# A change to a kernel

A Trainium2 kernel in raw Bass. Each change is traced through the code before it is run; then its result is given, and at the end why.

## The inputs

From the reference program:

~~~python
D_MODEL = 2048
BATCH = 1
SEQ = 256
DEPTH = 1
PLE_DIM = 256
ATTN_HEADS = 8
ATTN_HEAD_DIM = 128
ATTN_WIDTH = ATTN_HEADS * ATTN_HEAD_DIM
MOBA_BLOCK = 256
MOBA_TOPK = 3
MOBA_Q_BLOCK = 128
REL_BUCKETS = 32
REL_MAX_DISTANCE = 128
SSM_D_INNER = D_MODEL
SSM_HEAD_DIM = 64
SSM_HEADS = SSM_D_INNER // SSM_HEAD_DIM
SSM_GROUPS = 4
SSM_STATE = 128
SSM_CONV = 4
SSM_CHUNK = 256
SSM_CONV_DIM = SSM_D_INNER + 2 * SSM_GROUPS * SSM_STATE
SC_WIDTH = D_MODEL // 2
SC_CONV = 3
N_BRANCHES = 3
D_FF = 4 * D_MODEL
IN_PROJ_WIDTH = 3 * ATTN_WIDTH + SSM_D_INNER + SSM_CONV_DIM + SSM_HEADS + 3 * SC_WIDTH + N_BRANCHES * D_MODEL
NORM_EPS = 1e-6
NEG_INF = -1e30
kernel_name = "hybrid_moba_ssd_shortconv_trunk"
_drawn_inputs = setup_inputs
def setup_inputs(seed: int = 0) -> dict:
    key = jax.random.key(seed)
    ks = jax.random.split(key, 32)
    def w(k, fan_in, fan_out):
        return jax.random.normal(k, (DEPTH, fan_in, fan_out), jnp.float32) * fan_in ** -0.5
    def gain(k, width):
        return 1.0 + 0.05 * jax.random.normal(k, (DEPTH, width), jnp.float32)
    u = jax.random.uniform(ks[8], (DEPTH, SSM_HEADS), jnp.float32)
    dt0 = jnp.exp(u * (math.log(0.1) - math.log(0.001)) + math.log(0.001))
    return {
        "x": jax.random.normal(ks[0], (BATCH, SEQ, D_MODEL), jnp.float32),
        "p": jax.random.normal(ks[1], (DEPTH, BATCH, SEQ, PLE_DIM), jnp.float32),
        "rel_bias": 0.5 * jax.random.normal(ks[2], (REL_BUCKETS, ATTN_HEADS), jnp.float32),
        "g_mix_pre": gain(ks[3], D_MODEL),
        "w_in": w(ks[4], D_MODEL, IN_PROJ_WIDTH),
        "ssm_conv_w": jax.random.normal(ks[5], (DEPTH, SSM_CONV, SSM_CONV_DIM), jnp.float32) * SSM_CONV ** -0.5,
        "ssm_conv_b": 0.01 * jax.random.normal(ks[6], (DEPTH, SSM_CONV_DIM), jnp.float32),
        "ssm_dt_bias": dt0 + jnp.log(-jnp.expm1(-dt0)),
        "ssm_a_log": jnp.log(jax.random.uniform(ks[9], (DEPTH, SSM_HEADS), jnp.float32, 1.0, 16.0)),
        "ssm_d": 1.0 + 0.1 * jax.random.normal(ks[10], (DEPTH, SSM_HEADS), jnp.float32),
        "ssm_norm_g": gain(ks[11], SSM_D_INNER),
        "sc_conv_w": jax.random.normal(ks[12], (DEPTH, SC_CONV, SC_WIDTH), jnp.float32) * SC_CONV ** -0.5,
        "w_br_attn": w(ks[13], ATTN_WIDTH, D_MODEL),
        "w_br_ssm": w(ks[14], SSM_D_INNER, D_MODEL),
        "w_br_conv": w(ks[15], SC_WIDTH, D_MODEL),
        "w_out": w(ks[16], D_MODEL, D_MODEL),
        "g_mix_post": gain(ks[17], D_MODEL),
        "g_mlp_pre": gain(ks[18], D_MODEL),
        "w_mlp_up": w(ks[19], D_MODEL, D_FF),
        "w_mlp_down": w(ks[20], D_FF, D_MODEL),
        "g_mlp_post": gain(ks[21], D_MODEL),
        "g_ple_pre": gain(ks[22], D_MODEL),
        "w_ple_gate": w(ks[23], D_MODEL, D_MODEL),
        "w_ple_proj": w(ks[24], PLE_DIM, D_MODEL),
        "g_ple_post": gain(ks[25], D_MODEL),
    }
def setup_inputs(seed=0):
    import zlib
    import numpy as np
    out = dict(_drawn_inputs(seed))
    spreads = {}
    factors = {'ssm_conv_b': 8.0, 'g_ple_pre': 5.77}
    for name, (base, spread) in spreads.items():
        noise = np.random.default_rng([zlib.crc32(name.encode()), seed]).standard_normal(out[name].shape)
        drawn = base * np.exp(spread * noise) if base else spread * noise
        out[name] = __import__('jax').numpy.asarray(drawn.astype(out[name].dtype))
    for name, factor in factors.items():
        out[name] = (out[name] * factor).astype(out[name].dtype)
    return out
~~~

## The kernel

This version passes the check below. Parts that the changes do not touch are left out, as marked.

~~~python
from contextlib import ExitStack
import numpy as np
import concourse.bass as bass
from concourse import mybir
F32 = mybir.dt.float32
F32R = mybir.dt.float32r
ALU = mybir.AluOpType
ACT = mybir.ActivationFunctionType
AX = mybir.AxisListType
ds = bass.ds
P = 128
T = 256
D = 2048
DT = D // P
HEADS, BUCKETS = 8, 32
GROUPS, GROUP_HEADS, HEAD_DIM = 4, 8, 64
SSM_HEADS = GROUPS * GROUP_HEADS
EPS = 1e-6
MASKED = -1e30
CAUSAL = T + P
SLOTS = 4
# ... lines 22 to 47 left out
G_MIX_PRE, G_MLP_PRE, G_PLE_PRE, G_SSM, D_SKIP = (DT * i for i in range(5))
# ... lines 49 to 52 left out
def bucket_starts():
    n = np.arange(T)
    nf = np.maximum(n, 1).astype(np.float32)
    half = BUCKETS // 2
    large = half + (np.log(nf / np.float32(half)) / np.float32(np.log(128 / half))
                    * np.float32(BUCKETS - half)).astype(np.int32)
    bucket = np.where(n < half, n, np.minimum(large, BUCKETS - 1))
    return [int(np.searchsorted(bucket, b)) for b in range(BUCKETS)] + [T]
def build(nc, wstream, x_in, x_tok_in, p_in, consts_in, heads_in, rel_in, gains_in, out):
    bias_rows = nc.dram_tensor("bias_rows", [HEADS, P, CAUSAL], F32)
    decay_rows = nc.dram_tensor("decay_rows", [SSM_HEADS, T], F32)
    at = [(nc.sbuf_base + 63) // 64 * 64]
    def place(name, shape, dt=F32, where=None):
        size = 4 * int(np.prod(shape[1:]))
        if where is None:
            where = at[0]
            at[0] += (size + 31) // 32 * 32
        return nc.alloc_sbuf_tensor_at(name, shape, dt, offset=where)
# ... lines 71 to 75 left out
    whi = place("w_hi", [P, SLOTS, 1024], F32R)
    wlo = place("w_lo", [P, SLOTS, 1024], F32R)
# ... lines 78 to 84 left out
    bias = place("bias", [P, HEADS, T], where=w1)
    att = place("att", [P, CAUSAL], where=w1 + 8192)
    attT = place("att_T", [P, CAUSAL], where=w1 + 9728)
# ... lines 88 to 103 left out
    cb = place("cb", [P, GROUPS, CAUSAL], where=w3)
    a_rows = place("a_rows", [P, GROUP_HEADS, T], where=w3 + 6144)
# ... lines 106 to 108 left out
    decay = [place("decay0", [P, 4, CAUSAL], where=t0), place("decay1", [P, 4, CAUSAL], where=w2 + 24576)]
# ... lines 110 to 112 left out
    mask = place("mask", [P, CAUSAL], where=t0 + 18432)
    dt_tok = place("dt_tok", [P, 2, SSM_HEADS], where=t0 + 19968)
    a_tok = place("a_tok", [P, 2, SSM_HEADS], where=t0 + 20224)
# ... lines 116 to 128 left out
    bias_row = place("bias_row", [HEADS, CAUSAL], where=w3 + 1024)
# ... lines 130 to 155 left out
    with ctx:
        def sem(name):
            return ctx.enter_context(nc.semaphore(name))
        ps = ctx.enter_context(nc.psum_tensor("ps", [P, 8, 512], F32))
        pair = [ps[:, 2 * g:2 * g + 2, :] for g in range(2)]
        bank = [ps[:, i, :] for i in range(8)]
# ... lines 162 to 165 left out
        p_loaded, consts_loaded, gain_loaded = sem("p_loaded"), sem("consts_loaded"), sem("gain_loaded")
        x_hi, x_lo, v_copied, v_staged = sem("x_hi"), sem("x_lo"), sem("v_copied"), sem("v_staged")
        col_var, col_std, col_inverse = sem("col_var"), sem("col_std"), sem("col_inverse")
        heads_loaded, rel_loaded = sem("heads_loaded"), sem("rel_loaded")
        made, ident_made, mask_made = sem("made"), sem("ident_made"), sem("mask_made")
        bias_filled, bias_stored, bias_loaded = sem("bias_filled"), sem("bias_stored"), sem("bias_loaded")
        x_squared, x_sq_added, x_summed = sem("x_squared"), sem("x_sq_added"), sem("x_summed")
        var_ready, std_ready, rs_ready = sem("var_ready"), sem("std_ready"), sem("rs_ready")
        normed, normed_hi, normed_lo = sem("normed"), sem("normed_hi"), sem("normed_lo")
        x_tok_loaded, mix_gain_loaded, gains_loaded = (
            sem("x_tok_loaded"), sem("mix_gain_loaded"), sem("gains_loaded"))
        post_squared, post_gained, post_added, post_var, post_std, post_inverse = (
            sem("post_squared"), sem("post_gained"), sem("post_added"), sem("post_var"), sem("post_std"),
            sem("post_inverse"))
        pre_squared, pre_added, pre_var, pre_std, pre_inverse = (
            sem("pre_squared"), sem("pre_added"), sem("pre_var"), sem("pre_std"), sem("pre_inverse"))
        x_new, turned, turned_hi, turned_lo = sem("x_new"), sem("turned"), sem("turned_hi"), sem("turned_lo")
        emb_copied = sem("emb_copied")
        head_staged, scores_done = sem("head_staged"), sem("scores_done")
        logits_ready, negmax_ready, exp_ready = sem("logits_ready"), sem("negmax_ready"), sem("exp_ready")
        denom_inv, probs_ready, probsT_done = sem("denom_inv"), sem("probs_ready"), sem("probsT_done")
        probsT_copied = sem("probsT_copied")
        pv_done, y_att_hi = sem("pv_done"), sem("y_att_hi")
        sc_product, sc_taps, sc_gated, sc_hi = sem("sc_product"), sem("sc_taps"), sem("sc_gated"), sem("sc_hi")
        gate_ready, branch_gated = sem("gate_ready"), sem("branch_gated")
        m_turned, m_hi, m_lo = sem("m_turned"), sem("m_hi"), sem("m_lo")
        dt_summed, bc_taps, bc_ready, cb_done, cb_masked = (
            sem("dt_summed"), sem("bc_taps"), sem("bc_ready"), sem("cb_done"), sem("cb_masked"))
# ... lines 194 to 200 stand in the diff
        group_squared, group_summed = sem("group_squared"), sem("group_summed")
        group_var, group_std_ready, group_rs = sem("group_var"), sem("group_std_ready"), sem("group_rs")
        y_normed, y_ssm_hi, y_ssm_lo = sem("y_normed"), sem("y_ssm_hi"), sem("y_ssm_lo")
        p_hi, p_split = sem("p_hi"), sem("p_split")
        up_summed, hidden_hi = sem("up_summed"), sem("hidden_hi")
        ple_gate, emb_scaled, ple_gated, ple_squared, ple_gained = (
            sem("ple_gate"), sem("emb_scaled"), sem("ple_gated"), sem("ple_squared"), sem("ple_gained"))
        ple_added, ple_var, ple_std, ple_inverse = (
            sem("ple_added"), sem("ple_var"), sem("ple_std"), sem("ple_inverse"))
        out_ready, out_stored = sem("out_ready"), sem("out_stored")
        block = ctx.enter_context(nc.Block())
        def two(tensor, i):
            return tensor[:, ds(2 * i, 2)]
        BRANCHES = 8
        NORM_AT = (10, 12, 14, 15)
        UP_COPIES = BLOCK0["gm"] - BRANCHES
        gate = ev.rearrange("p a b t -> p (a b t)").rearrange("p (k n) -> p k n", k=2)
        def m_bank(j, odd):
            return bank[4 + j % 2 * 2 + odd].rearrange("p (a t) -> p a t", a=2)
        NEXT = ("mlp", "ple")
        def turned_tile(kt):
            return bank[4 + kt // 4 % 2 * 2 + kt % 2][:, kt // 2 % 2 * T:kt // 2 % 2 * T + T]
        OUT_PARTS = ((0, 0, 1024), (0, 1024, 1024), (1, 0, 1024), (1, 1024, 512), (1, 1536, 512))
        @block.sync
        def _(sp):
            def load_x(i):
                sp.dma_start(xT[:, 4 * i:4 * i + 4, :], x_in[:, 4 * i:4 * i + 4, :]).then_inc(x_loaded[i], 16)
# ... lines 228 to 237 left out
            with sp.Fori(1, UNITS // SLOTS) as it:
                for s in range(SLOTS):
                    sp.wait_ge(lo_ready, it * SLOTS + (s + 1 - SLOTS))
                    sp.dma_start(raw[:, s, :], wstream[ds(it * SLOTS + s, 1)]
# ... lines 242 to 250 left out
        def _(act):
            def split_hi(e, c):
# ... lines 253 to 256 left out
                act.activation(whi[:, s, :], raw[:, s, :], ACT.Copy).then_inc(hi_ready, 1)
# ... lines 258 to 272 left out
            def split_x(j):
                act.wait_ge(x_loaded[j], 16)
                for kt in range(4 * j, 4 * j + 4):
                    act.activation(act0[:, kt, 0, :], xT[:, kt, :], ACT.Copy,
                                   scale=consts[:, G_MIX_PRE + kt:G_MIX_PRE + kt + 1]).then_inc(x_hi, 1)
# ... lines 278 to 280 left out
            def copy_v(b):
# ... lines 282 to 284 left out
                for t in range(2):
                    i = act.activation(v_tok[:, t, 512 * b:512 * b + 512], pair[b][:, t, :], ACT.Copy,
                                       scale=rs_col[:, t:t + 1])
# ... lines 288 to 330 left out
            with act.Fori(0, 8) as h:
                for c in range(8):
                    step(h * 8, U + c)
                    if c == 1:
                        act.wait_ge(negmax_ready, h + 1)
                        act.activation(att[:, 0:P], att[:, 0:P], ACT.Exp, bias=negmax[:, 0:1],
                                       accum_out=denom[:, 0:1])
                        act.activation(att[:, P:CAUSAL], att[:, P:CAUSAL], ACT.Exp, bias=negmax[:, 1:2],
                                       accum_out=denom[:, 1:2]).then_inc(exp_ready, 1)
                    if c == 6:
                        act.wait_ge(pv_done, h + 1)
                        act.activation(y_att[:, ds(h, 1), 0, :], bank[7][:, 0:T], ACT.Copy)\
# ... lines 343 to 347 left out
            step(0, U + 1)
            act.wait_ge(unit_done, U + 2)
            act.wait_ge(block_done, B - 1)
            act.activation(right[0:SSM_HEADS, B % 2, 0, :], bank[2 * (B % 2)][0:SSM_HEADS, T:2 * T],
                           ACT.Copy).then_inc(right_copied, 1)
            for name in ("ga", "gc"):
                U, B = UNIT0[name], BLOCK0[name]
                with act.Fori(0, 4) as it:
                    for c in range(12):
                        step(it * 12, U + c)
                        if c == 8:
                            sigmoid_gate(it * 12, U + 7, it, B)
                        if c == 7 and name == "ga":
                            act.wait_ge(sc_gated, it + 1)
                            act.activation(y_sc[:, ds(it * 2, 2), 0, :], conv[:, ds(it * 2 + 8, 2), :],
                                           ACT.Copy).then_inc(sc_hi, 1)
            U, B = UNIT0["xs"], BLOCK0["xs"]
            for c in range(8):
                step(0, U + c)
                if c == 0:
                    act.wait_ge(bc_taps, 16)
                    act.activation(bc[:, :, :], bc[:, :, :], ACT.Silu).then_inc(bc_ready, 1)
                if c == 1:
                    act.wait_ge(soft_dve, 1)
                    act.activation(s_exp[:, :], s_abs[:, :], ACT.Exp).then_inc(soft_act, 1)
                    act.activation(ah[:, :], head_consts[:, 1:2], ACT.Exp).then_inc(soft_act, 1)
                    act.wait_ge(soft_dve, 2)
                    act.activation(s_log[:, :], s_one[:, :], ACT.Ln).then_inc(soft_act, 1)
# ... lines 376 to 384 stand in the diff
            def group(g, first=False, last=False):
                for c in range(16):
# ... lines 387 to 397 stand in the diff
                        copy_right(g * 16, U + c, g * 4, B + c // 4)
                    if c == 6:
                        act.wait_ge(xs_taps, g * 4 + 4)
                        act.activation(xs[:, :, :], xs[:, :, :], ACT.Silu).then_inc(xs_ready, 1)
                    if c == 12:
                        act.wait_ge(block_done, g * 4 + (B + 2))
                        act.activation(z[:, :, :], z[:, :, :], ACT.Silu).then_inc(z_ready, 1)
                    if c == 15:
                        act.wait_ge(y_gated, g + 1)
                        act.activation(group_sq[:, :, :], z[:, :, :], ACT.Square).then_inc(group_squared, 1)
            group(0, first=True)
            with act.Fori(1, GROUPS - 1) as g:
                group(g)
            group(GROUPS - 1, last=True)
            U, B = UNIT0["gm"], BLOCK0["gm"]
            def split_merged(j):
                for odd in range(2):
                    act.wait_ge(m_turned, 2 * j + odd + 1)
                    act.activation(act3[:, 4 * j + odd:4 * j + odd + 3:2, 0, :], m_bank(j, odd), ACT.Copy)\
                       .then_inc(m_hi, 1)
            sigmoid_gate(0, U - 1, 0, B)
            for c in range(56):
                step(0, U + c)
                if c == 1:
                    group_std(GROUPS - 1)
                if c == 3:
                    group_hi(GROUPS - 1)
                if c % 16 == 12:
# ... lines 426 to 449 left out
            def turned_split(k, j, gain):
                for kt in range(4 * j, 4 * j + 4):
                    if kt % 4 < 2:
                        act.wait_ge(turned, 8 * k + 2 * j + kt % 2 + 1)
                    else:
                        act.wait_ge(turned_lo, 16 * k + kt - 1)
                    act.activation(act1[:, kt, 0, :], turned_tile(kt), ACT.Copy,
                                   scale=consts[:, gain + kt:gain + kt + 1]).then_inc(turned_hi, 1)
# ... lines 458 to 510 left out
            def gated(b):
# ... lines 512 to 514 left out
                for t in range(2):
                    act.activation(gate[:, t, :], pair[(B + b) % 2][:, t, :], ACT.Sigmoid,
                                   scale=pre_rs[:, t:t + 1]).then_inc(ple_gate, 1)
# ... lines 518 to 549 left out
        def _(dve):
            def split_lo(e, c):
                s = c % SLOTS
                dve.wait_ge(hi_ready, e + (c + 1))
                dve.tensor_tensor(wlo[:, s, :], raw[:, s, :], whi[:, s, :], ALU.subtract)\
# ... lines 555 to 563 left out
            def column(i):
                return consts[:, ds(i, 1)]
            def norm_x(j):
# ... lines 567 to 575 left out
                for b in (2 * j, 2 * j + 1):
                    dve.wait_ge(normed_hi, b + 1)
                    dve.tensor_tensor(act1[:, 2 * b:2 * b + 2, 1, :], ev[:, b % 2],
                                      act1[:, 2 * b:2 * b + 2, 0, :], ALU.subtract).then_inc(normed_lo, 1)
            def rest_x(j):
                for kt in range(4 * j, 4 * j + 4):
                    dve.wait_ge(x_hi, kt + 1)
                    dve.scalar_tensor_tensor(act0[:, kt, 1, :], xT[:, kt, :],
                                             consts[:, G_MIX_PRE + kt:G_MIX_PRE + kt + 1], act0[:, kt, 0, :],
                                             ALU.mult, ALU.subtract).then_inc(x_lo, 1)
# ... lines 586 to 599 left out
            for c in range(16):
# ... lines 601 to 610 left out
                if c == 9:
                    dve.wait_ge(x_summed, 1)
                    dve.tensor_scalar(rs_col[:, :], bank[5][:, 0:2], 1.0 / D, EPS, ALU.mult, ALU.add)\
                       .then_inc(col_var, 1)
                    dve.tensor_scalar(rs[:, :], bank[4][:, 0:T], 1.0 / D, EPS, ALU.mult, ALU.add)\
# ... lines 616 to 630 left out
            with dve.Fori(1, 4) as it:
                for c in range(8):
                    step(it * 8, U + c)
                    if c % 4 == 3:
                        sum_to(qk[:, ds(it * 4 + 2 * (c // 4), 2), :], it * 2, B + c // 4, block_done)
# ... lines 636 to 638 left out
            with dve.Fori(0, 8) as h:
                for c in range(8):
                    step(h * 8, U + c)
                    if c == 0:
                        dve.wait_ge(scores_done, h + 1)
                        scale = float(P) ** -0.5
                        dve.scalar_tensor_tensor(att[:, 0:P], bank[4][:, 0:P], scale,
                                                 bias[:, ds(h, 1), P:T], ALU.mult, ALU.add)
                        dve.scalar_tensor_tensor(att[:, P:CAUSAL], bank[4][:, P:CAUSAL], scale,
                                                 bias[:, ds(h, 1), 0:T], ALU.mult, ALU.add)\
# ... lines 649 to 651 left out
                        dve.tensor_reduce(negmax[:, 1:2], att[:, P:CAUSAL], AX.X, ALU.max, negate=True)\
                           .then_inc(negmax_ready, 1)
                    if c == 2:
# ... lines 655 to 658 left out
                        dve.tensor_scalar(att[:, P:CAUSAL], att[:, P:CAUSAL], denom[:, 1:2], None, ALU.mult)\
                           .then_inc(probs_ready, 1)
                    if c == 4:
                        dve.wait_ge(probsT_done, h + 1)
                        dve.tensor_copy(attT[:, :], bank[6][:, 0:CAUSAL]).then_inc(probsT_copied, 1)
                    if c == 6:
                        dve.wait_ge(y_att_hi, h + 1)
                        dve.tensor_tensor(y_att[:, ds(h, 1), 1, :], bank[7][:, 0:T],
                                          y_att[:, ds(h, 1), 0, :], ALU.subtract)
                    if c % 4 == 3:
                        sum_to(conv[:, ds(h * 4 + 2 * (c // 4), 2), :], h * 2, B + c // 4, block_done)
# ... lines 670 to 674 left out
            dve.scalar_tensor_tensor(dt_raw[:, :], bank[2 * (B % 2)][0:SSM_HEADS, 0:T], head_consts[:, 0:1],
# ... lines 676 to 686 left out
            def sc_step(it, c):
                ch = conv[:, ds(it * 2, 2), :]
                y = conv[:, ds(it * 2 + 8, 2), :]
                def tap(k, shift):
                    for t in range(2):
                        w = column(it * 6 + (SC_W + 3 * t + k))
                        src = conv[:, ds(it * 2 + t, 1), 0:T - shift]
                        dst = conv[:, ds(it * 2 + (8 + t), 1), shift:T]
# ... lines 695 to 710 left out
                if c == 6:
                    dve.wait_ge(sc_taps, it * 3 + 3)
                    dve.tensor_tensor(y, y, conv[:, ds(it * 2 + 16, 2), :], ALU.mult).then_inc(sc_gated, 1)
                if c == 8:
                    dve.wait_ge(sc_hi, it + 1)
                    dve.tensor_tensor(y_sc[:, ds(it * 2, 2), 1, :], y, y_sc[:, ds(it * 2, 2), 0, :],
                                      ALU.subtract)
# ... lines 718 to 727 left out
            def bc_step(it, c):
# ... lines 729 to 733 left out
                for t in range(2):
                    conv4(lambda a, b: conv[:, ds(it * 2 + (24 + t), 1), a:b],
                          lambda a, b: bc[:, ds(it * 2 + t, 1), a:b], it * 2 + (16 + t), k,
                          bc_taps if t else None)
            for i, (name, side) in enumerate((("ga", sc_step), ("gc", bc_step))):
                U, B = UNIT0[name], BLOCK0[name]
                with dve.Fori(0, 4) as it:
                    for c in range(12):
                        step(it * 12, U + c)
                        side(it, c)
                        if c == 11:
                            gate_branch(it * 12, U + 11, it, 4 * i + 1, ds(it * 512, 512), first=i == 0)
            U, B = UNIT0["xs"], BLOCK0["xs"]
            for c in range(8):
# ... lines 748 to 755 left out
                    dve.tensor_scalar(s_dif[:, :], s_one[:, :], -1.0, None, ALU.add).then_inc(soft_dve, 1)
                    dve.wait_ge(soft_dve, 3)
                    dve.tensor_scalar(s_a[:, :], s_dif[:, :], 0.0, None, ALU.is_equal).then_inc(soft_dve, 1)
                    dve.wait_ge(soft_dve, 4)
                    dve.tensor_tensor(s_dif[:, :], s_dif[:, :], s_a[:, :], ALU.add).then_inc(soft_dve, 1)
                    dve.wait_ge(soft_act, 3)
                    dve.tensor_tensor(s_log[:, :], s_log[:, :], s_a[:, :], ALU.add).then_inc(soft_dve, 1)
                    dve.wait_ge(soft_dve, 6)
                    dve.reciprocal(s_dif[:, :], s_dif[:, :]).then_inc(soft_dve, 1)
                    dve.tensor_tensor(s_log[:, :], s_log[:, :], s_exp[:, :], ALU.mult).then_inc(soft_dve, 1)
                    dve.wait_ge(soft_dve, 8)
                    dve.tensor_tensor(s_log[:, :], s_log[:, :], s_dif[:, :], ALU.mult).then_inc(soft_dve, 1)
                    dve.wait_ge(soft_dve, 9)
                    dve.scalar_tensor_tensor(dtv[:, :], dt_raw[:, :], 0.0, s_log[:, :], ALU.max, ALU.add)\
                       .then_inc(soft_dve, 1)
                    dve.memset(s_one[:, :], 1.0).then_inc(soft_dve, 1)
                    dve.wait_ge(soft_dve, 11)
                    dve.tensor_scalar(s_a[:, :], dtv[:, :], ah[:, 0:1], -1.0, ALU.mult, ALU.mult)\
                       .then_inc(soft_dve, 1)
                    dve.wait_ge(soft_dve, 12)
                    dve.tensor_tensor_scan(a_cum[:, :], s_one[:, :], s_a[:, :], 0.0, ALU.mult, ALU.add)\
                       .then_inc(a_ready, 1)
                if c == 3:
                    dve.wait_ge(mask_made, 3)
                    for g in range(GROUPS):
                        dve.wait_ge(cb_done, g + 1)
                        dve.tensor_tensor(cb[:, g, :], bank[4 + g][:, 0:CAUSAL], mask[:, :], ALU.mult)\
                           .then_inc(cb_masked, 1)
# ... lines 784 to 808 stand in the diff
                    conv4(lambda a, b: ev[:, t // 2, t % 2, a:b], lambda a, b: xs[:, t, a:b],
                          g * 4 + t, k, xs_taps if t == 3 else None)
            def group_variance(g):
                dve.wait_ge(group_summed, g + 1)
                dve.tensor_scalar(rg[:, :], bank[4][:, 0:T], 1.0 / 512, EPS, ALU.mult, ALU.add)\
                   .then_inc(group_var, 1)
            def group_norm(g):
                dve.wait_ge(group_std_ready, g + 1)
                dve.reciprocal(rg[:, :], rg[:, :]).then_inc(group_rs, 1)
                dve.wait_ge(group_rs, g + 1)
                for t in range(4):
                    ins = dve.scalar_tensor_tensor(z[:, t, :], z[:, t, :], column(g * 4 + (G_SSM + t)),
                                                   rg[:, :], ALU.mult, ALU.mult)
                ins.then_inc(y_normed, 1)
            def group_lo(g):
                dve.wait_ge(y_ssm_hi, g + 1)
                dve.tensor_tensor(act2[:, ds(g * 4, 4), 1, :], z[:, :, :], act2[:, ds(g * 4, 4), 0, :],
                                  ALU.subtract).then_inc(y_ssm_lo, 1)
            def group(g, first=False, last=False):
                for c in range(16):
                    step(g * 16, U + c)
                    if c == 0:
                        dve.wait_ge(block_done, g * 4 + B)
                        dve.wait_ge(lo_ready, g * 16 + (U + 1 + LEAD))
                        taps(g, 3)
                    if c == 1:
                        dve.wait_ge(xs_taps, g * 4 + 1)
                        taps(g, 2)
                        if not first:
                            group_variance(g - 1)
                    if c == 2 and not first:
                        group_norm(g - 1)
                    if c == 3:
                        if first:
                            dve.wait_ge(lo_ready, U + c + 1 + LEAD)
                        else:
                            group_lo(g - 1)
                            dve.wait_ge(y_ssm_lo, g)
                        sum_to(z[:, 0:2, :], g * 4, B, block_done, BRANCHES)
                    if c == 4:
                        dve.wait_ge(xs_taps, g * 4 + 2)
                        taps(g, 1)
                    if c == 5:
# ... lines 852 to 858 stand in the diff
                    if c == 9:
                        dve.wait_ge(xsT_done, g + 1)
                        for k in range(2):
                            ins = dve.tensor_tensor(
                                xdt[:, k, :].rearrange("p (h d) -> p h d", d=HEAD_DIM),
                                bank[4 + k].rearrange("p (h d) -> p h d", d=HEAD_DIM),
# ... lines 865 to 872 stand in the diff
                        dve.wait_ge(y_done, g * 2 + 2)
                        for t in range(4):
                            ins = dve.scalar_tensor_tensor(
                                xs[:, t, :], xs[:, t, :], column(g * 4 + (D_SKIP + t)),
                                bank[6 + t // 2][:, t % 2 * T:t % 2 * T + T], ALU.mult, ALU.add)
                        ins.then_inc(y_skipped, 1)
                        dve.wait_ge(y_skipped, g + 1)
                        dve.wait_ge(z_ready, g + 1)
                        dve.tensor_tensor(z[:, :, :], xs[:, :, :], z[:, :, :], ALU.mult).then_inc(y_gated, 1)
            group(0, first=True)
            with dve.Fori(1, GROUPS - 1) as g:
                group(g)
            group(GROUPS - 1, last=True)
            U, B = UNIT0["gm"], BLOCK0["gm"]
            def merged_rest(j):
                for odd in range(2):
                    dve.wait_ge(m_hi, 2 * j + odd + 1)
                    dst = act3[:, 4 * j + odd:4 * j + odd + 3:2]
                    dve.tensor_tensor(dst[:, :, 1, :], m_bank(j, odd), dst[:, :, 0, :], ALU.subtract)\
                       .then_inc(m_lo, 1)
            for c in range(56):
                step(0, U + c)
                if c == 1:
                    group_variance(GROUPS - 1)
                if c == 2:
                    group_norm(GROUPS - 1)
                if c == 3:
                    group_lo(GROUPS - 1)
# ... lines 901 to 906 left out
            dve.tensor_tensor(p_act[:, :, 1, :], pT[:, :, :], p_act[:, :, 0, :], ALU.subtract).then_inc(p_split, 1)
# ... lines 908 to 928 left out
            def turned_rest(k, j, gain):
                for kt in range(4 * j, 4 * j + 4):
                    dve.wait_ge(turned_hi, 16 * k + kt + 1)
                    dve.scalar_tensor_tensor(act1[:, kt, 1, :], turned_tile(kt),
                                             consts[:, gain + kt:gain + kt + 1], act1[:, kt, 0, :],
                                             ALU.mult, ALU.subtract).then_inc(turned_lo, 1)
# ... lines 935 to 971 left out
            def hidden(be, qe, b):
# ... lines 973 to 979 left out
                dve.tensor_tensor(act2[:, 2 * b:2 * b + 2, 1, :], ev[:, b % 2],
                                  act2[:, 2 * b:2 * b + 2, 0, :], ALU.subtract)
# ... lines 982 to 992 left out
            def post_gain(b, dst):
                n = slice(512 * b, 512 * b + 512)
                dve.wait_ge(block_done, BLOCK0["ple"] - 3 + b)
                dve.tensor_tensor(dst, y[:, :, n], gain_mlp[:, n].unsqueeze(1).to_broadcast([P, 2, 512]), ALU.mult)\
# ... lines 997 to 1064 left out
            for k, n0, n in OUT_PARTS:
                at_ = slice(n0, n0 + n)
                dve.scalar_tensor_tensor(x_tok[:, k, at_], emb_gain[:, k, at_], ple_rs[:, k:k + 1],
                                         x_tok[:, k, at_], ALU.mult, ALU.add).then_inc(out_ready, 1)
        @block.gpsimd
        def _(pool):
# ... lines 1071 to 1078 left out
            pool.memset(bias_row[:, T:CAUSAL], MASKED)
            starts = bucket_starts()
            for b in range(BUCKETS):
                first, end = T - starts[b + 1], T - starts[b]
                ins = pool.tensor_copy(bias_row[:, first:end], rel[:, b:b + 1].to_broadcast([HEADS, end - first]))
            ins.then_inc(bias_filled, 1)
# ... lines 1085 to 1093 left out
            for h in range(HEADS):
                pool.wait_ge(unit_done, 32 + h)
                shifted = bass.AP(tensor=bias_rows.ap().tensor, offset=h * P * CAUSAL + P - 1,
                                  ap=[[CAUSAL - 1, P], [1, T]])
                pool.dma_start(bias[:, h, :], shifted).then_inc(bias_loaded, 16)
            pool.wait_ge(block_done, BLOCK0["att"])
            pool.wait_ge(v_copied, 2)
            pool.tensor_copy(q_h[:, :], qk[:, 0, :]).then_inc(head_staged, 1)
            pool.tensor_copy(v_h[:, :, :], v_tok[:, :, 0:P]).then_inc(v_staged, 1)
            with pool.Fori(1, HEADS) as h:
                pool.wait_ge(scores_done, h)
                pool.tensor_copy(q_h[:, :], qk[:, ds(h, 1), :]).then_inc(head_staged, 1)
                pool.wait_ge(pv_done, h)
                pool.tensor_copy(v_h[:, :, :], v_tok[:, :, ds(h * P, P)]).then_inc(v_staged, 1)
            for i in range(4):
                pool.wait_ge(normed, 8)
                pool.wait_ge(unit_done, UNIT0["ga"] + 8 * i)
                n = slice(1024 * (i % 2), 1024 * (i % 2) + 1024)
                pool.dma_start(x_tok[:, i // 2, n], x_tok_in[:, i // 2, n]).then_inc(x_tok_loaded, 16)
            pool.wait_ge(block_done, BLOCK0["xs"])
            pool.memset(mask[:, :], 1.0).then_inc(mask_made, 1)
            pool.wait_ge(mask_made, 1)
            for first, n in ((0, T), (T, P)):
                pool.affine_select(out=mask[:, first:first + n], in_=mask[:, first:first + n],
                                   compare_op=ALU.is_ge, fill=0.0, base=0, pattern=[[1, n]],
                                   channel_multiplier=-1).then_inc(mask_made, 1)
            pool.wait_ge(a_ready, 1)
            pool.dma_start(decay_rows.ap(), a_cum[:, :]).then_inc(a_stored, 16)
            pool.wait_ge(a_stored, 16)
            rows = decay_rows.ap()
            def load_rows(first, half):
                pool.dma_start(a_rows[:, 4 * half:4 * half + 4, :],
                               rows[ds(first + 4 * half, 4), :].partition_broadcast(P))\
                    .then_inc(a_rows_loaded[half], 16)
            load_rows(0, 0)
# ... lines 1129 to 1135 stand in the diff
            for i, (tile, after) in enumerate(((gain_mlp, 16), (gain_ple, 24))):
                pool.wait_ge(unit_done, UNIT0["mlp"] + after)
                pool.dma_start(tile[:, :], gains_in[i + 1].partition_broadcast(P)).then_inc(gains_loaded, 16)
            pool.wait_ge(gains_loaded, 32)
            for b in range(4):
                n = slice(512 * b, 512 * b + 512)
                pool.wait_ge(unit_done, UNIT0["mlp"] + 40 if b < 2 else UNIT0["ple"] + 10)
                pool.wait_ge(emb_copied, b + 1)
                for k in range(2):
                    i = pool.tensor_tensor(emb_gain[:, k, n], emb[:, k, n], gain_ple[:, n], ALU.mult)
                i.then_inc(emb_scaled, 1)
        @block.tensor
        def _(pe):
            def products(e, c, act_of, kts, be, bc_, first, last, tiles=2, place=None, split=None):
                s, g = c % SLOTS, bc_ % 2
                place = place or (lambda i, t: i * 256 + t * P)
                if first and (bc_ >= 2 or not isinstance(be, int)):
                    pe.wait_ge(block_done, be + (bc_ - 1))
# ... lines 1154 to 1166 stand in the diff
                s = c % SLOTS
                pe.wait_ge(lo_ready, e + (c + 1))
                for i in range(2):
                    if split is not None:
                        pe.wait_ge(turned_lo, split + kt + i + 1)
                    if raw_x:
                        pe.wait_ge(x_lo, kt + i + 1)
                    for t in range(2):
                        out_ = into[:, t, :]
                        hi = acts[:, kt + i, 0, t * P:t * P + P]
                        lo = acts[:, kt + i, 1, t * P:t * P + P]
                        n = slice(512 * i, 512 * i + 512)
                        pe.matmul(out_, hi, whi[:, s, n], start=first and i == 0, stop=False)
                        pe.matmul(out_, hi, wlo[:, s, n], start=False, stop=False)
                        mm = pe.matmul(out_, lo, whi[:, s, n], start=False, stop=last and i == 1)
                mm.then_inc(unit_done, 1)
            def rows_block(e, c, acts, be, bc_):
                pe.wait_ge(block_done, be + (bc_ - 1))
                for j in range(8):
                    rows_unit(e, c + j, acts, 2 * j, pair[bc_ % 2], j == 0, j == 7)
            def unit(e, c, act_of, j, be, bc_, n=BLOCK, split=None):
                pe.wait_ge(lo_ready, e + (c + 1))
                products(e, c, act_of, range(4 * j, 4 * j + 4), be, bc_, j == 0, j == n - 1, split=split)\
                    .then_inc(unit_done, 1)
            def of(tensor):
                return lambda kt: tensor[:, kt]
            pe.wait_ge(made, 1)
            for i in range(24):
                pe.matmul(bank[6][:, 0:P], ones[:, :], ones[:, :], start=True, stop=True)
            for c in range(16):
                rows_unit(0, c, act0, 2 * (c % 8), pair[c // 8], c % 8 == 0, c % 8 == 7, raw_x=c < 8)
                if c == 8:
                    pe.wait_ge(x_sq_added, 8)
                    for t in range(2):
                        pe.matmul(bank[5][:, t:t + 1], x_sq[:, 0, t * P:t * P + P], ones[:, 0:1],
                                  start=True, stop=True)
                    pe.matmul(bank[4][:, 0:T], ones[:, :], x_sq[:, 0, 0:T], start=True, stop=True)\
# ... lines 1204 to 1216 left out
            with pe.Fori(0, 8) as h:
                for c in range(8):
                    unit(h * 8, U + c, of(act1), c % 4, h * 2, B + c // 4)
                    if c == 0:
                        pe.wait_ge(head_staged, h + 1)
                        pe.matmul(bank[4][:, 0:P], q_h[:, 0:P], qk[:, ds(h + 8, 1), 0:P].squeeze(1),
                                  start=True, stop=True)
                        pe.matmul(bank[4][:, P:CAUSAL], q_h[:, P:T], qk[:, ds(h + 8, 1), :].squeeze(1),
                                  start=True, stop=True).then_inc(scores_done, 1)
                    if c == 3:
                        pe.wait_ge(probs_ready, h + 1)
                        for k in range(3):
                            mm = pe.transpose(bank[6][:, k * P:k * P + P], att[:, k * P:k * P + P], ident[:, :])
                        mm.then_inc(probsT_done, 1)
                    if c == 5:
                        pe.wait_ge(v_staged, h + 1)
                        pe.wait_ge(probsT_copied, h + 1)
                        pe.matmul(bank[7][:, 0:T], v_h[:, 0, :], attT[:, 0:T], start=True, stop=False)
                        pe.matmul(bank[7][:, P:T], v_h[:, 1, :], attT[:, T:CAUSAL], start=False, stop=True)\
                          .then_inc(pv_done, 1)
            U, B = UNIT0["dt"], BLOCK0["dt"]
            for j in range(2):
                pe.wait_ge(lo_ready, U + j + 1)
                products(0, U + j, of(act1), range(8 * j, 8 * j + 8), 0, B, j == 0, j == 1, tiles=1,
# ... lines 1241 to 1259 left out
            for c in range(8):
                unit(0, U + c, of(act1), c % 4, 0, B + c // 4)
                if c == 2:
                    pe.wait_ge(bc_ready, 1)
                    for g in range(GROUPS):
                        pe.matmul(bank[4 + g][:, 0:T], bc[:, g, 0:P], bc[:, 4 + g, :], start=True, stop=True)
                        pe.matmul(bank[4 + g][:, T:CAUSAL], bc[:, g, P:T], bc[:, 4 + g, P:T],
                                  start=True, stop=True).then_inc(cb_done, 1)
                if c == 5:
                    pe.wait_ge(a_ready, 1)
                    pe.wait_ge(cb_masked, GROUPS)
                    for i, src in enumerate((dtv, a_cum)):
                        for k in range(2):
                            mm = pe.transpose(bank[4][:, 64 * i + 32 * k:64 * i + 32 * k + 32],
                                              src[:, k * P:k * P + P], ident[0:SSM_HEADS, 0:SSM_HEADS])
                    mm.then_inc(tok_done, 1)
            U, B = UNIT0["ssd"], BLOCK0["ssd"]
            pe.wait_ge(tok_copied, 1)
            def sum_group(g):
                pe.wait_ge(group_squared, g + 1)
                for t in range(4):
                    mm = pe.matmul(bank[4][:, 0:T], ones[:, :], group_sq[:, t, :], start=t == 0, stop=t == 3)
                mm.then_inc(group_summed, 1)
            def group(g, first=False, last=False):
                for c in range(16):
# ... lines 1285 to 1292 left out
                    if c == 8:
                        pe.wait_ge(xs_ready, g + 1)
                        for k in range(2):
                            for t in range(4):
                                mm = pe.transpose(bank[4 + k][:, t * P:t * P + P], xs[:, t, k * P:k * P + P],
                                                  ident[:, :])
                        mm.then_inc(xsT_done, 1)
                    if c in (11, 13):
                        half = c // 13
                        pe.wait_ge(xdt_ready, g + 1)
                        pe.wait_ge(mix_ready[half], g + 1)
                        for i in range(4):
                            h = 4 * half + i
                            y = bank[6 + half][HEAD_DIM * (i % 2):HEAD_DIM * (i % 2 + 1), i // 2 * T:i // 2 * T + T]
                            pe.matmul(y, xdt[:, 0, h * HEAD_DIM:(h + 1) * HEAD_DIM], decay[half][:, i, 0:T],
                                      start=True, stop=False)
                            mm = pe.matmul(y[:, P:T], xdt[:, 1, h * HEAD_DIM:(h + 1) * HEAD_DIM],
                                           decay[half][:, i, T:CAUSAL], start=False, stop=True)
                        mm.then_inc(y_done, 1)
# ... lines 1312 to 1315 left out
            def turn_merged(j):
# ... lines 1317 to 1319 left out
                for odd in range(2):
                    for a in range(2):
                        for t in range(2):
                            kt = 4 * j + 2 * a + odd
                            mm = pe.transpose(m_bank(j, odd)[:, a, t * P:t * P + P],
                                              merged[:, t, kt * P:kt * P + P], ident[:, :])
                    mm.then_inc(m_turned, 1)
# ... lines 1327 to 1353 left out
            def turn_chunk(k, j):
# ... lines 1355 to 1359 left out
                for odd in range(2):
                    for kt in (4 * j + odd, 4 * j + odd + 2):
                        for t in range(2):
                            mm = pe.transpose(turned_tile(kt)[:, t * P:t * P + P],
                                              x_tok[:, t, kt * P:kt * P + P], ident[:, :])
                    mm.then_inc(turned, 1)
# ... lines 1366 to 1417 left out
    first = blocks[:2].transpose(1, 0, 2, 3)
# ... lines 1419 to 1492 left out
~~~

## The check

Each version is built for the chip and then run in the instruction-level simulator with its race detector on. The run must end, and the outputs must be finite and agree with the reference within bounds. A version can fail by a data race, a semaphore race, a deadlock, NaN or inf, wrong values, a read of memory that it has not written, or a refusal by the build. The simulator fills memory that was never written with NaN and refuses most reads of bytes that still belong to an earlier tile.

## Change 1, to the kernel above

~~~diff
--- before.py
+++ after.py
@@ -194,7 +194,7 @@
         soft_dve, soft_act = sem("soft_dve"), sem("soft_act")
         a_ready, a_stored, tok_done, tok_copied = sem("a_ready"), sem("a_stored"), sem("tok_done"), sem("tok_copied")
         a_rows_loaded = [sem("a_rows_loaded0"), sem("a_rows_loaded1")]
-        seg_ready, decay_ready = sem("seg_ready"), sem("decay_ready")
+        decay_ready = [sem("decay_ready0"), sem("decay_ready1")]
         mix_ready = [sem("mix_ready0"), sem("mix_ready1")]
         xs_taps, xs_ready, xsT_done, xdt_ready = sem("xs_taps"), sem("xs_ready"), sem("xsT_done"), sem("xdt_ready")
         y_done, z_ready, y_skipped, y_gated = sem("y_done"), sem("z_ready"), sem("y_skipped"), sem("y_gated")
@@ -376,9 +376,21 @@
                 if c % 4 == 3:
                     copy_right(0, U + c, 0, B + c // 4)
             U, B = UNIT0["ssd"], BLOCK0["ssd"]
+            act.wait_ge(tok_copied, 1)
             def group_std(g):
                 act.wait_ge(group_var, g + 1)
                 act.activation(rg[:, :], rg[:, :], ACT.Sqrt).then_inc(group_std_ready, 1)
+            def decays(g, half, two_, first):
+                if two_ == 0:
+                    act.wait_ge(a_rows_loaded[half], g * 16 + 16)
+                    if not first:
+                        act.wait_ge(y_done, g * 2)
+                for i in (2 * two_, 2 * two_ + 1):
+                    h = 4 * half + i
+                    act.activation(decay[half][:, i, 0:T], a_rows[:, h, :], ACT.Exp,
+                                   bias=a_tok[:, 0, ds(g * 8 + h, 1)])
+                    act.activation(decay[half][:, i, T:CAUSAL], a_rows[:, h, P:T], ACT.Exp,
+                                   bias=a_tok[:, 1, ds(g * 8 + h, 1)]).then_inc(decay_ready[half], 1)
             def group_hi(g):
                 act.wait_ge(y_normed, g + 1)
                 act.activation(act2[:, ds(g * 4, 4), 0, :], z[:, :, :], ACT.Copy).then_inc(y_ssm_hi, 1)
@@ -387,11 +399,8 @@
                     step(g * 16, U + c)
                     if c == 1 and not first:
                         group_std(g - 1)
-                    if c in (7, 9):
-                        half = c // 9
-                        act.wait_ge(seg_ready, g * 2 + (half + 1))
-                        act.activation(decay[half][:, :, :], decay[half][:, :, :], ACT.Exp)\
-                           .then_inc(decay_ready, 1)
+                    if c in (2, 3, 4, 5):
+                        decays(g, c // 4, c % 2, first)
                     if c == 3 and not first:
                         group_hi(g - 1)
                     if c % 4 == 3 and not (last and c > 8):
@@ -784,25 +793,17 @@
                 if c == 6:
                     dve.wait_ge(tok_done, 1)
                     dve.tensor_copy(dt_tok[:, :, :], bank[4][:, 0:64].rearrange("p (k h) -> p k h", k=2))
-                    dve.tensor_copy(a_tok[:, :, :], bank[4][:, 64:128].rearrange("p (k h) -> p k h", k=2))\
+                    dve.tensor_scalar(a_tok[:, :, :], bank[4][:, 64:128].rearrange("p (k h) -> p k h", k=2), -1.0,
+                                      None, ALU.mult)\
                        .then_inc(tok_copied, 1)
                 if c % 4 == 3:
                     sum_to(ev[:, c // 4], 0, B + c // 4, block_done, BRANCHES)
             U, B = UNIT0["ssd"], BLOCK0["ssd"]
             dve.wait_ge(tok_copied, 1)
-            def segments(g, half):
-                dve.wait_ge(a_rows_loaded[half], g * 16 + 16)
-                for i in range(4):
-                    h = 4 * half + i
-                    dve.tensor_scalar(decay[half][:, i, 0:T], a_rows[:, h, :], a_tok[:, 0, ds(g * 8 + h, 1)],
-                                      0.0, ALU.subtract, ALU.min)
-                    ins = dve.tensor_scalar(decay[half][:, i, T:CAUSAL], a_rows[:, h, P:T],
-                                            a_tok[:, 1, ds(g * 8 + h, 1)], 0.0, ALU.subtract, ALU.min)
-                ins.then_inc(seg_ready, 1)
             def mix(g, half):
-                dve.wait_ge(decay_ready, g * 2 + (half + 1))
-                dve.tensor_tensor(decay[half][:, :, :], decay[half][:, :, :],
-                                  cb[:, ds(g, 1), :].to_broadcast([P, 4, CAUSAL]), ALU.mult)\
+                dve.wait_ge(decay_ready[half], g * 4 + 4)
+                dve.scalar_tensor_tensor(decay[half][:, :, :], decay[half][:, :, :], 1.0,
+                                         cb[:, ds(g, 1), :].to_broadcast([P, 4, CAUSAL]), ALU.min, ALU.mult)\
                    .then_inc(mix_ready[half], 1)
             def taps(g, k):
                 for t in range(4):
@@ -852,7 +853,7 @@
                         dve.wait_ge(xs_taps, g * 4 + 3)
                         taps(g, 0)
                     if c in (6, 8):
-                        segments(g, c // 8)
+                        mix(g, c // 8)
                     if c == 7:
                         dve.wait_ge(lo_ready, g * 16 + (U + c + 1 + LEAD))
                         sum_to(z[:, 2:4, :], g * 4, B + 1, block_done, BRANCHES)
@@ -865,8 +866,6 @@
                                 dt_tok[:, k, ds(g * 8, 8)].unsqueeze(2).to_broadcast([P, 8, HEAD_DIM]),
                                 ALU.mult)
                         ins.then_inc(xdt_ready, 1)
-                    if c in (10, 11):
-                        mix(g, c - 10)
                     if c in (11, 15) and not last:
                         sum_to(ev[:, c // 4 - 2], g * 4, B + c // 4, block_done, BRANCHES)
                     if c == 14:
@@ -1129,7 +1128,7 @@
             load_rows(0, 1)
             with pool.Fori(0, GROUPS - 1) as g:
                 for half in range(2):
-                    pool.wait_ge(seg_ready, g * 2 + (half + 1))
+                    pool.wait_ge(decay_ready[half], g * 4 + 4)
                     load_rows(g * 8 + 8, half)
             pool.wait_ge(unit_done, UNIT0["out"])
             pool.dma_start(gain_mix[:, :], gains_in[0].partition_broadcast(P)).then_inc(mix_gain_loaded, 16)
@@ -1154,13 +1153,14 @@
                 for i, kt in enumerate(kts):
                     if split is not None:
                         pe.wait_ge(turned_lo, split + kt + 1)
+                    a = act_of(kt)
                     for t in range(tiles):
                         at_ = place(i, t)
-                        out_ = bank[2 * g + t]
-                        a = act_of(kt)
-                        pe.matmul(out_, whi[:, s, at_:at_ + P], a.rearrange("p a t -> p (a t)"),
+                        pe.matmul(bank[2 * g + t], whi[:, s, at_:at_ + P], a.rearrange("p a t -> p (a t)"),
                                   start=first and i == 0, stop=False)
-                        mm = pe.matmul(out_[:, T:2 * T], wlo[:, s, at_:at_ + P], a[:, 0, :],
+                    for t in range(tiles):
+                        at_ = place(i, t)
+                        mm = pe.matmul(bank[2 * g + t][:, T:2 * T], wlo[:, s, at_:at_ + P], a[:, 0, :],
                                        start=False, stop=last and i == len(kts) - 1)
                 return mm
             def rows_unit(e, c, acts, kt, into, first, last, split=None, raw_x=False):
~~~

### Trace

1. The hunks in order:
 - `seg_ready` goes; `decay_ready` becomes two semaphores.
 - ScalarE waits on `tok_copied`. New `decays` reads `a_rows` and `a_tok` and writes `decay[half]`.
 - ScalarE calls `decays` at c = 2..5, replacing the whole-tile Exp at c = 7 and 9.
 - VectorE stores `a_tok` negated. `segments` goes. `mix` gains `ALU.min` with 1.0.
 - `mix` moves from c = 10, 11 to c = 6, 8.
 - The Pool reload waits on `decay_ready[half]`.
 - `products` on TensorE issues both full products before both `wlo` products.

2. Indices of `decays(g, c // 4, c % 2, first)`: c=2 gives half 0, two_ 0, i 0,1. c=3 gives half 0, two_ 1, i 2,3. c=4 and c=5 give half 1 with i 0,1 and 2,3. All eight heads are written, each as 256 plus 128 columns, which fills CAUSAL = 384. The waits with `two_ == 0` run at c=2 and c=4, before each half's first access.

3. Counts. Each head adds one to `decay_ready[half]`, so a group adds 4 per half. Group 0 ends at 4, group 2 at 12, group 3 at 16, matching `g * 4 + 4` in `mix`. The increment sits on the second activation of a head; ScalarE's queue is strict FIFO and the first activation is ahead of it. Could a later group satisfy a wait meant for this one? ScalarE in g+1 needs `a_rows_loaded[half]` at `16g + 32`, and Pool issues that load only after its own `decay_ready[half] >= g * 4 + 4`. It also needs `y_done >= 2g+2`, which lies behind both mixes. No early fill is possible.

4. Does the DMA overwrite `a_rows` while it is read? Pool waits for all four heads of the half, then `load_rows(g * 8 + 8, half)` writes only that half. `pool.Fori(0, GROUPS - 1)` runs g = 0, 1, 2, giving four loads per half with the initial ones: 64 = 3 * 16 + 16. Both ends match.

5. Does ScalarE overwrite `decay` under TensorE? In group 1 it waits `y_done >= 2`; TensorE adds one at c=11 and one at c=13 of group 0. For g=3 the value is 6. This covers both halves before c=2, and c=4 follows in order. The preceding write by `mix` is ordered through `mix_ready` and `y_done`.

6. Is there an alias hazard from writing `decay` earlier? In group 0 ScalarE waits `tok_copied`, which follows VectorE's earlier scratch work and TensorE's transposes of `dtv` and `a_cum`. The store of `a_cum` is ordered by `a_stored`, then `a_rows_loaded`. For later groups, `group_std(g - 1)` at c=1 waits `group_var`, itself after `group_summed`, so the `group_sq` reads are finished before c=2. The left-out lines hide the rest of the layout; no printed placement overlaps a live tile there.

7. Does the move create a cycle? ScalarE at group g c=2 waits on y work from g-1. At c=15 of g-1 it already waited `y_gated >= g`, which follows `y_done >= 2g`, so nothing new is awaited. VectorE c=6 needs ScalarE c=3, and VectorE c=8 needs ScalarE c=5. ScalarE's c=3 `group_hi` needs `y_normed` from VectorE c=2. TensorE takes the mixed tiles only at c=11 and 13. Within the printed waits the chain moves forward.

8. `mix` and `cb`: `cb` was written by VectorE at c=3 of `xs`, and VectorE's later wait on `tok_done` covers those writes, through TensorE's wait on `cb_masked`. The output is in place over the same elements. The scalar 1.0 is an immediate, and both tensors are SBUF. The ScalarE bias is a `[P, 1]` SBUF pointer, the operand form the Trainium skill's ScalarE page gives for bias. VectorE reads `bank[4]` once with one tensor input, also legal.

9. `products`: per bank the order is start on all 512 columns, then `wlo` on T:2T without start. Banks 2g and 2g+1 are separate, so the second start does not clear the first bank's bits. For `tiles=1` nothing changes. The returned `mm` is still the last one issued, and matmuls complete in program order. This hunk closes.

10. Values. The old code formed exp(min(a_row - a_tok, 0)). The new code forms exp(a_row - a_tok) first and clamps after. The sign is right: bias is -a_tok. Mathematically min(exp(d), 1) equals exp(min(d, 0)), so causal entries keep their value apart from rounding.

11. How large can d be where the query precedes the key? `s_a` is `dtv * ah * -1`, so `a_cum` falls with time. Take partition s = 127 and column t = 0 of the first block: d = the sum of dt * A over 127 tokens, positive. The same holds for the second diagonal block.

12. Numbers for that sum. `ssm_a_log` is log of uniform 1 to 16, so A reaches about 16. `dt_bias` near log(0.1) = -2.3 for the largest heads; the raw projection has spread about 1, so softplus averages near 0.15. A head with A = 12 and that dt gives 12 * 0.15 * 127 = 229. Even dt 0.08 with A = 10 gives 102. Fp32 exp overflows above about 88.7. With 32 heads spread over both ranges, several should cross it.

13. The result is +inf in `decay[half]` where the query precedes the key, written by the Exp activation at c=2 to 5. The old `ALU.min` with 0.0 prevented exactly this. Does inf reach TensorE? VectorE takes min(inf, 1.0) = 1.0, then multiplies by `cb`, whose masked entry is 0: result 0. So no NaN reaches y and the output would stay finite. The inf nevertheless stands in SBUF and is read by `mix`.

14. Weighing. Counts, write-after-read orders, progress and PSUM flags close on quoted lines. The remaining fault is numerical: the unclamped Exp makes inf on the way from these inputs on every schedule, though the following clamp hides it from the output. If intermediate non-finite values count, the first failure would be in group processing at the Exp. If only outputs count, the version should pass. The forecast leans narrowly to inf on the way.

Verdict before the run: it produces NaN or inf (chance of passing: 46 in 100).

### Result

The version produced NaN or inf.

~~~text
NonfiniteError: dt.float32@a_rows_75_set+1536:[[2048, 128], [1, 256]]_acted has 293 nonfinite elements, 0.8941650390625%
~~~

## Why change 1 failed

Another version passed the same check. Against the failing version (the hunks that bear on the fault; 2 others are left out):

~~~diff
--- before.py
+++ after.py
@@ -380,17 +381,21 @@
             def group_std(g):
                 act.wait_ge(group_var, g + 1)
                 act.activation(rg[:, :], rg[:, :], ACT.Sqrt).then_inc(group_std_ready, 1)
-            def decays(g, half, two_, first):
-                if two_ == 0:
+            def segments(g, half, two, first):
+                if two == 0:
                     act.wait_ge(a_rows_loaded[half], g * 16 + 16)
                     if not first:
                         act.wait_ge(y_done, g * 2)
-                for i in (2 * two_, 2 * two_ + 1):
+                for i in (2 * two, 2 * two + 1):
                     h = 4 * half + i
-                    act.activation(decay[half][:, i, 0:T], a_rows[:, h, :], ACT.Exp,
-                                   bias=a_tok[:, 0, ds(g * 8 + h, 1)])
-                    act.activation(decay[half][:, i, T:CAUSAL], a_rows[:, h, P:T], ACT.Exp,
-                                   bias=a_tok[:, 1, ds(g * 8 + h, 1)]).then_inc(decay_ready[half], 1)
+                    act.activation(decay[half][:, i, 0:T], a_rows[:, h, :], ACT.Relu,
+                                   bias=a_tok[:, 0, ds(g * 8 + h, 1)], scale=-1.0)
+                    act.activation(decay[half][:, i, T:CAUSAL], a_rows[:, h, P:T], ACT.Relu,
+                                   bias=a_tok[:, 1, ds(g * 8 + h, 1)], scale=-1.0).then_inc(seg_ready[half], 1)
+            def decay_exp(g, half):
+                act.wait_ge(seg_ready[half], g * 4 + 4)
+                act.activation(decay[half][:, :, :], decay[half][:, :, :], ACT.Exp, scale=-1.0)\
+                   .then_inc(decay_ready[half], 1)
             def group_hi(g):
                 act.wait_ge(y_normed, g + 1)
                 act.activation(act2[:, ds(g * 4, 4), 0, :], z[:, :, :], ACT.Copy).then_inc(y_ssm_hi, 1)
@@ -399,8 +404,12 @@
                     step(g * 16, U + c)
                     if c == 1 and not first:
                         group_std(g - 1)
-                    if c in (2, 3, 4, 5):
-                        decays(g, c // 4, c % 2, first)
+                    if c == 4:
+                        decay_exp(g, 0)
+                    if c in (1, 2, 4, 5):
+                        segments(g, c // 4, (c - 1) % 3, first)
+                    if c == 5:
+                        decay_exp(g, 1)
                     if c == 3 and not first:
                         group_hi(g - 1)
                     if c % 4 == 3 and not (last and c > 8):
@@ -793,17 +802,16 @@
                 if c == 6:
                     dve.wait_ge(tok_done, 1)
                     dve.tensor_copy(dt_tok[:, :, :], bank[4][:, 0:64].rearrange("p (k h) -> p k h", k=2))
-                    dve.tensor_scalar(a_tok[:, :, :], bank[4][:, 64:128].rearrange("p (k h) -> p k h", k=2), -1.0,
-                                      None, ALU.mult)\
+                    dve.tensor_copy(a_tok[:, :, :], bank[4][:, 64:128].rearrange("p (k h) -> p k h", k=2))\
                        .then_inc(tok_copied, 1)
                 if c % 4 == 3:
                     sum_to(ev[:, c // 4], 0, B + c // 4, block_done, BRANCHES)
             U, B = UNIT0["ssd"], BLOCK0["ssd"]
             dve.wait_ge(tok_copied, 1)
             def mix(g, half):
-                dve.wait_ge(decay_ready[half], g * 4 + 4)
-                dve.scalar_tensor_tensor(decay[half][:, :, :], decay[half][:, :, :], 1.0,
-                                         cb[:, ds(g, 1), :].to_broadcast([P, 4, CAUSAL]), ALU.min, ALU.mult)\
+                dve.wait_ge(decay_ready[half], g + 1)
+                dve.tensor_tensor(decay[half][:, :, :], decay[half][:, :, :],
+                                  cb[:, ds(g, 1), :].to_broadcast([P, 4, CAUSAL]), ALU.mult)\
                    .then_inc(mix_ready[half], 1)
             def taps(g, k):
                 for t in range(4):
~~~

The message names the read `a_rows` at element 1536, rows of 2048. 1536 = 6 × 256 is head `h = 6`, so this is the 256-column `act.activation(decay[half][:, i, 0:T], a_rows[:, h, :], ACT.Exp, ...)` in `decays`, with half 1, i = 2, at c = 5. With the negated `a_tok` as bias the exponent is `a_cum[t] - a_cum[s]`. It is positive where the query t precedes the key s, because `s_a` is negative and `a_cum` falls. Fp32 exp overflows above about 88.7. Here 293 of 128 × 256 = 32768 results did, which is the printed 0.894 percent.

The old `segments` applied `0.0, ALU.subtract, ALU.min` before Exp. The change clamps only afterwards, with `1.0` and `ALU.min` in `mix`, and the checker tests the activation's own result.

The repair's `ACT.Relu` with `scale=-1.0` and the un-negated `a_tok` gives max(a_tok - a_row, 0). Exp with `scale=-1.0` then stays at or below 1. That cures the overflow. The rule comes from the message, the arithmetic from the code.

On a chip harm looks unlikely (not run): an infinity or a huge value clamps to 1.0 and meets the zero that `mask` put in `cb`.

The trace in hindsight. The forecast was right. Steps 11 to 13 decided it: exponent positive where the query precedes the key, Exp before the clamp, infinity in `decay[half]`. Recounted: 12 × 0.15 × 127 is about 229, 0.08 × 10 × 127 about 102, and four loads give 64 = 3 × 16 + 16.

Step 12 estimated the size of dt and guessed that several heads would cross 88.7; the message confirms overflow in one activation, head 6 of a group. The doubt left in step 14, whether an intermediate infinity counts, is settled: it does. Step 6 rested partly on the left-out placement lines, and this run does not settle it.

To carry over. When a clamp moves from before an Exp to after it, bound the exponent over masked positions too, since this check rejects a non-finite result of the activation itself even if a later min and a zero mask would hide it.
